# A change to a kernel

A Trainium2 kernel in raw Bass. Each change is traced through the code before it is run; then its result is given, and at the end why.

## The inputs

From the reference program:

~~~python
D_MODEL = 1024
BATCH = 1
SEQ = 512
DEPTH = 2
GRID_W = 64
CTX_LEN = 256
N_MIXERS = 4
N_MOD = 9
EPS = 1e-6
ROPE_BASE = 10000.0
Q_BLOCK = 128
NEG_INF = -1e30
D_FF = 2816
POOL_WINDOWS = (2, 4, 8, 16)
POOL_GROUPS = len(POOL_WINDOWS)
POOL_G = D_MODEL // POOL_GROUPS
DIFF_HEADS = 8
DIFF_DH = D_MODEL // (2 * DIFF_HEADS)
MLA_HEADS = 16
MLA_Q_RANK = 384
MLA_KV_RANK = 256
MLA_NOPE = 64
MLA_ROPE = 32
MLA_V = D_MODEL // MLA_HEADS
NA_HEADS = 16
NA_DH = D_MODEL // NA_HEADS
NA_KH = 8
NA_KW = 16
kernel_name = 'hybrid_interleaved_dit_ctx_prefix'
_drawn_inputs = setup_inputs
def setup_inputs(seed: int = 0) -> dict:
    key = jax.random.key(seed)
    ks = iter(jax.random.split(key, 40))
    D = D_MODEL
    def nrm(shape, s):
        return jax.random.normal(next(ks), shape, jnp.float32) * s
    def gain(shape):
        return 1.0 + nrm(shape, 0.05)
    nA, nB, nC, nD = (n_layers_of(m) for m in range(N_MIXERS))
    return {
        'x': nrm((BATCH, SEQ, D), 1.0),
        'c': nrm((BATCH, D), 1.0),
        'ctx': nrm((BATCH, CTX_LEN, D), 1.0),
        'c_ctx': nrm((D,), 1.0),
        'ada_w': nrm((DEPTH, D, N_MOD * D), 0.5 * D ** -0.5),
        'ada_b': nrm((DEPTH, N_MOD * D), 0.02),
        'norm_g': gain((DEPTH, 3, D)),
        'ffn_w_in': nrm((DEPTH, 2, D, 2 * D_FF), D ** -0.5),
        'ffn_w_out': nrm((DEPTH, 2, D_FF, D), D_FF ** -0.5),
        'pool_w': nrm((nA, POOL_GROUPS, POOL_G, POOL_G), POOL_G ** -0.5),
        'pool_b': nrm((nA, POOL_GROUPS, POOL_G), 0.02),
        'pool_scale': gain((nA, D)),
        'diff_w_qkv': nrm((nB, D, 3 * D), D ** -0.5),
        'diff_qk_g': gain((nB, 2, DIFF_DH)),
        'diff_lambda': nrm((nB, 4, DIFF_DH), 0.1),
        'diff_sub_g': gain((nB, 2 * DIFF_DH)),
        'diff_w_o': nrm((nB, D, D), D ** -0.5),
        'mla_w_dq': nrm((nC, D, MLA_Q_RANK), D ** -0.5),
        'mla_q_g': gain((nC, MLA_Q_RANK)),
        'mla_w_uq': nrm((nC, MLA_Q_RANK, MLA_HEADS * (MLA_NOPE + MLA_ROPE)), MLA_Q_RANK ** -0.5),
        'mla_w_dkv': nrm((nC, D, MLA_KV_RANK + MLA_ROPE), D ** -0.5),
        'mla_kv_g': gain((nC, MLA_KV_RANK)),
        'mla_w_ukv': nrm((nC, MLA_KV_RANK, MLA_HEADS * (MLA_NOPE + MLA_V)), MLA_KV_RANK ** -0.5),
        'mla_qk_g': gain((nC, 2, MLA_NOPE + MLA_ROPE)),
        'mla_w_o': nrm((nC, MLA_HEADS * MLA_V, D), (MLA_HEADS * MLA_V) ** -0.5),
        'na_w_qkv': nrm((nD, D, 3 * D), D ** -0.5),
        'na_qk_g': gain((nD, 2, NA_DH)),
        'na_rpb': nrm((nD, NA_HEADS, 2 * NA_KH - 1, 2 * NA_KW - 1), 0.5),
        'na_w_o': nrm((nD, D, D), D ** -0.5),
    }
def setup_inputs(seed=0):
    import zlib
    import numpy as np
    out = dict(_drawn_inputs(seed))
    spreads = {}
    factors = {'pool_b': 8.0,
     'pool_scale': 3.896,
     'diff_qk_g': 7.379,
     'diff_lambda': 3.151,
     'diff_sub_g': 5.537}
    for name, (base, spread) in spreads.items():
        noise = np.random.default_rng([zlib.crc32(name.encode()), seed]).standard_normal(out[name].shape)
        drawn = base * np.exp(spread * noise) if base else spread * noise
        out[name] = jnp.asarray(drawn.astype(out[name].dtype))
    for name, factor in factors.items():
        out[name] = (out[name] * factor).astype(out[name].dtype)
    return out
~~~

## The kernel

This version passes the check below. Parts that the changes do not touch are left out, as marked.

~~~python
from contextlib import ExitStack
import numpy as np
import concourse.bass as bass
from concourse import mybir
F32 = mybir.dt.float32
F32R = mybir.dt.float32r
BF16 = mybir.dt.bfloat16
ALU = mybir.AluOpType
ACT = mybir.ActivationFunctionType
AX = mybir.AxisListType
P = 128
D = 1024
DC = D // P
NL, NX = 512, 256
NT = NL + NX
GRID_W = 64
D_FF = 2816
FC = D_FF // P
PARTS = 2
FP = FC // PARTS
OUT_PAIRS = DC // 2
PART_PAIRS = FP + OUT_PAIRS
# ... lines 23 to 28 left out
HALO = PAD
BAND = P + 2 * HALO
HEADS = 8
DH = D // (2 * HEADS)
DV = 2 * DH
TT = NT // P
QT = NL // P
LAM_INIT = 0.8 - 0.6 * float(np.exp(-0.3 * 1))
BLKS = (1, 2)
BLK_WHOLE = 3
BLK_PARTS = {1: ((11, 6, 3, 0), (17, 5, 0, 3)),
             2: ((0, 6, 3, 8), (6, 6, 0, 11), (12, 5, 0, 17), (17, 5, 0, 22))}
BLK_AT = {1: PART_PAIRS, 2: 0}
BLK_PAIRS = {k: BLK_AT[k] + BLK_WHOLE + OUT_PAIRS * len(BLK_PARTS[k]) for k in BLKS}
HN = NT // 2
HK = DC // 2
Q = HK * P
PAIR_BLK = FFN_PAIRS + 1 + BLK_PAIRS[1]
PAIR_WO = PAIR_BLK + BLK_PAIRS[2]
PAIR_FFN = (0, FFN_PAIRS + 1, PAIR_BLK, PAIR_WO + OUT_PAIRS)
PAIR_POOL = FFN_PAIRS
PAIRS = PAIR_FFN[3] + FFN_PAIRS
C_ADA_B, C_NORM_G, C_POOL_S = 0, 72, 96
# ... lines 52 to 68 left out
SUM_LAG = 2
def beside(k, pair, lag=1):
    n = pair - lag
    if k == 3 or not 0 <= n < ADA_COUNT[k]:
        return 0
    return 1 if k == 0 and n < ADA_L0 else 2
# ... lines 75 to 78 left out
def spans(k, before, start, end, lag=1):
# ... lines 80 to 85 left out
def build(nc, x, ctx_in, c, c_ctx, ada_w, ada_b, norm_g, w_in, w_out, pool_w, pool_b, pool_scale,
          w_qkv, qk_g, lam_p, sub_g, w_o, rope, edge, ident_in, out):
    stack = ExitStack()
    with stack:
        def sb(name, shape, dt=F32, on=stack):
            return on.enter_context(nc.sbuf_tensor(name, shape, dt))
        def sem(name):
            return stack.enter_context(nc.semaphore(name))
        xT = sb("xT", [P, DC, NT])
        late = ExitStack()
        ostage = sb("ostage", [P, QT, D], F32, late)
        late.close()
        h_hi = sb("h_hi", [P, DC, NT], F32R)
        h_lo = sb("h_lo", [P, DC, NT], F32R)
        KMAX = 12
        w_raw = sb("w_raw", [P, 2, KMAX * P])
        w_hi = sb("w_hi", [P, 2, KMAX * P], F32R)
        w_lo = sb("w_lo", [P, 2, KMAX * P], F32R)
# ... lines 104 to 112 left out
        gate = sb("gate", [P, 3, 2, DC])
# ... lines 114 to 134 left out
        a_hi = sb("a_hi", [P, FP, NT], F32R, ffn)
        a_lo = sb("a_lo", [P, FP, NT], F32R, ffn)
        ffn.close()
        blk = ExitStack()
        KP = BLK_PARTS[2][0][1]
        b_hi = sb("b_hi", [P, KP, NT], F32R, blk)
        b_lo = sb("b_lo", [P, KP, NT], F32R, blk)
# ... lines 142 to 145 left out
        u_held = sb("u_held", [P, 2, HN], F32, blk)
        t_last = sb("t_last", [P, Q], F32, blk)
# ... lines 148 to 153 stand in the diff
        sums_gap = sb("sums_gap", [P, 2 * NT], F32, sums)
        sum_f32 = sb("sum_f32", [P, 4, 2, HN], F32, sums)
# ... lines 156 to 200 left out
        sq = sb("sq", [P, 2, NT])
        sqa = sb("sqa", [P, NT])
        xn = sb("xn", [P, 2, NT])
        HELD = BAND + 2 * HALO
# ... lines 205 to 208 left out
        pu = stack.enter_context(nc.psum_tensor("pu", [P, 4, 512], F32))
        pv = stack.enter_context(nc.psum_tensor("pv", [P, 4, 512], F32))
        def ps(ch, s):
            return pu[:, ch, 0:NL] if s == 0 else pu[:, 2 + ch, 0:NX]
        def wo_banks(ch, s):
            return pv[:, ch, 0:NL]
        SEG = (slice(0, NL), slice(NL, NT))
# ... lines 216 to 273 left out
        raw_ready = [sem(f"raw_ready{i}") for i in range(2)]
        hi_ready = [sem(f"hi_ready{i}") for i in range(2)]
        split_ready = [sem(f"split_ready{i}") for i in range(2)]
        unit_done = [sem(f"unit_done{i}") for i in range(2)]
        psum_used = [sem(f"psum_used{i}") for i in range(2)]
        acthi_ready = sem("acthi_ready")
        act_ready = sem("act_ready")
        sq_ready = sem("sq_ready")
        sqa_step = sem("sqa_step")
        tail_lat = sem("tail_lat")
        tail_add = sem("tail_add")
# ... lines 285 to 292 left out
        h_ready = [sem(f"h_ready{i}") for i in range(2)]
# ... lines 294 to 300 left out
        ot_done = sem("ot_done")
# ... lines 302 to 307 stand in the diff
        blk_hi = sem("blk_hi")
# ... lines 309 to 316 left out
        blk_shi = sem("blk_shi")
# ... lines 318 to 324 stand in the diff
        qsq_ready = sem("qsq_ready")
# ... lines 326 to 357 left out
        FIRST_BANK = [pu[:, 0], pu[:, 1], pv[:, 2], pv[:, 3], pu[:, 2], pu[:, 3]]
        aw = [t[:].rearrange("p a b -> p (a b)").rearrange("p (k c) -> p k c", k=DC) for t in (w_raw, w_hi, w_lo)]
# ... lines 360 to 374 left out
        def wslot(t, ch, k):
# ... lines 376 to 385 stand in the diff
            return s if i < 5 else 0
        def tiles(i, s):
            return ((0, QT), (QT, TT))[s] if i < 5 else ((0, QT // 2), (QT // 2, QT))[s]
        def sum_cols(s):
            return pv[:, s, s * NX:s * NX + 2 * TT]
        def first_at(m, c_):
# ... lines 392 to 397 stand in the diff
        NORM_K = (0, 1, 2, 0, 1, 2)
        NORM_N = (NT, NT, NT, NT, NT, NL)
        FFN_N = (NT, NT, NT, NL)
        FFN_NORM = (1, 3, 4)
        FFN_IN = (0, 2, 3, 5)
# ... lines 403 to 423 left out
        def _(sp):
            xr = x.rearrange("b (t p) d -> p (b t) d", p=P)
            cr = ctx_in.rearrange("b (t p) d -> p (b t) d", p=P)
# ... lines 427 to 432 stand in the diff
            def load_granule(k, n, layer):
                src = ada_w[layer - 1].rearrange("(b k p) (u n) -> p b k u n", p=P, b=2, n=ADA_COLS)
                u = ada_unit(k, n, layer)
                for b in range(2):
                    sp.wait_ge(ada_half[b], ADA_BASE[k] + n + 1)
                    sp.dma_start(ada_raw[:, b], src[:, b, :, u, :]).then_inc(ada_in[b], 16)
            def load_unit(ch, pair, dst, src):
                sp.wait_ge(split_ready[ch], pair + 1)
                sp.dma_start(dst, src).then_inc(raw_ready[ch], 16)
            def load_block(k):
                wi = w_in[k // 2, k % 2].rearrange("(k p) (u n) -> p k u n", p=P, n=P)
                wo = w_out[k // 2, k % 2].rearrange("(k p) (m n) -> p k m n", p=P, n=P)
                def quarters(g, f):
                    for ch, b in ((GATE, 0), (UP, 0), (UP, 1), (GATE, 1)):
                        sp.wait_ge(blk_free[2 * ch + b], g + 1)
                        sp.dma_start(raw_quarter(ch, b).rearrange("p (k c) -> p k c", k=HK),
                                     wi[:, b * HK:(b + 1) * HK, ch * FC + f, :]).then_inc(blk_in[2 * ch + b], 16)
# ... lines 450 to 456 stand in the diff
                        load_granule(k, BLK_AT[k] + f - 1, ada)
                for f0, kp, whole, g0 in BLK_PARTS[k]:
                    n = kp - whole
                    for ch in range(2):
                        sp.wait_ge(split_ready[ch], pair + 1)
                    with sp.Fori(0, n) as i:
# ... lines 463 to 472 stand in the diff
# ... lines 473 to 478 left out
                def out_pair(q, m, ada):
                    for ch in range(2):
                        load_unit(ch, PAIR_FFN[n] + q * PART_PAIRS + FP + m, wslot(w_raw, ch, FP),
                                  wo[:, q, :, 2 * m + ch, :])
                    if ada:
                        load_granule(n, q * PART_PAIRS + FP + m - 1, ada)
# ... lines 485 to 521 left out
            load_ffn(1)
# ... lines 523 to 531 stand in the diff
            sp.wait_ge(aw_split, 2 * HEADS)
# ... lines 533 to 546 left out
        def _(gp):
# ... lines 548 to 552 left out
            gp.wait_ge(const_ready, 4)
            def add(i, step, r, x0, x1):
                if adds_before(i) + step:
                    gp.wait_ge(sqa_step, adds_before(i) + step)
# ... lines 557 to 562 stand in the diff
                    if m in at:
                        at[m]()
                for s_ in range(2):
                    r = seg(i, s_)
                    gp.wait_ge(sq_ready, sq_before(i) + DC - 1 + 2 * s_)
# ... lines 568 to 590 left out
            def inv_rms_tokens(i, s_):
                t0, t1 = tiles(i, s_)
                gp.wait_ge(var_ready, 2 * i + s_ + 1)
                nc.gpsimd.tensor_tensor(rms[:, t0:t1], var[:, 1, t0:t1], nhalf[:, t0:t1], ALU.pow).then_inc(rms_ready, 1)
# ... lines 595 to 653 left out
            out_rms(HEADS - 1)
            sum_chunks(5)
# ... lines 656 to 664 stand in the diff
                act.wait_ge(ada_step, DC * (c + 1) + 1)
                act.wait_ge(ada_red, c + 1)
                act.activation(ada_parts[:, 0, :], ada_acc[:].rearrange("p s n -> p (s n)"), ACT.Copy).then_inc(part_ready, 1)
# ... lines 668 to 671 left out
            def silu_pair(pair, f, n, nxt, k, p, ada, hi_first=False, next_hi=None, to=a_hi):
                if ada[1]:
                    other_parts(k, p - SUM_LAG)
                act.wait_ge(unit_done[0], pair + 2)
                if hi_first:
                    split_hi(0, pair + 1, nxt)
# ... lines 678 to 684 stand in the diff
                        split_hi(0, pair + 1, nxt)
                if ada[0]:
# ... lines 687 to 693 stand in the diff
            def square(i, m, ch, chunk):
                n = NORM_N[i]
                if not (isinstance(m, int) and m == 0):
                    act.wait_ge(sqa_step, adds_before(i) + 2 * m - 1)
                act.activation(sq[:, ch, 0:n], xT[:, chunk, 0:n], ACT.Square).then_inc(sq_ready, 1)
            def square_out(i, pair, m):
                for ch in range(2):
                    act.wait_ge(psum_used[ch], pair + 2)
                    square(i, m, ch, 2 * m + ch if isinstance(m, int) else bass.ds(2 * m + ch, 1))
            def square_tail(i, s_, ch):
# ... lines 704 to 712 stand in the diff
                square_tail(i, 1, 0)
            def tail_rest(i):
                next_hi(i, 1)
# ... lines 716 to 731 stand in the diff
                    if k in BLKS and q:
# ... lines 733 to 735 left out
                    p0 = q * PART_PAIRS
# ... lines 737 to 749 left out
                    def out_pair(m, nxt_, ada):
                        p = p0 + FP + m
                        if ada[1]:
                            other_parts(k, p - SUM_LAG)
                        for ch in range(2):
                            if nxt_:
                                split_hi(ch, PAIR_FFN[k] + p + 1, nxt_)
                            if ada[0] and ch == 0:
                                first_part(k, p - 1)
                        if squares:
                            square_out(FFN_NORM[k], PAIR_FFN[k] + p, m)
# ... lines 761 to 832 left out
            def block_act(k):
                p0, z = BLK_AT[k], BLKS.index(k)
                b, parts = PAIR_FFN[k] + p0, BLK_PARTS[k]
                for f in range(BLK_WHOLE):
# ... lines 837 to 843 stand in the diff
                    block_pair_act(g0, whole, True, None, (z + 1) * int(whole > 0))
                    with act.Fori(1, n - 1) as i:
# ... lines 846 to 851 left out
                    def out_pair(m, ahead=False):
                        for ch in range(2):
                            if ahead:
                                block_ahead_hi(g0 + n, pair + OUT_PAIRS, ch)
                            else:
# ... lines 857 to 874 stand in the diff
                act.wait_ge(xn_ready[s_], DC * i + j + 1)
                act.activation(h_hi[:, j, r], xn[:, j % 2, r], ACT.Identity,
# ... lines 877 to 958 left out
            def weights_hi(g, i):
                for b in range(2):
                    act.wait_ge(ta_done, 2 * (QT * g + i) + b + 2)
# ... lines 962 to 968 stand in the diff
                act.wait_ge(oT_ready, g + 2)
                act.wait_ge(ors_done, g + 1)
                act.activation(ob[:], oT[:, bass.ds(g, 1), :].rearrange("p o q -> p (o q)"), ACT.Square).then_inc(osq_ready, 1)
# ... lines 972 to 974 left out
            def attn_act(h, do_a, do_b, do_c):
# ... lines 976 to 978 left out
# ... lines 979 to 992 stand in the diff
# ... lines 993 to 1076 left out
        def _(pe):
            def chunk(ch, j, k, x_hi, x_lo, n, banks=ps):
                hi, lo = wslot(w_hi, ch, k), wslot(w_lo, ch, k)
# ... lines 1080 to 1084 left out
            def chunk_seg(i_, ch, s_, j, k, x_hi, x_lo):
                hi, lo = wslot(w_hi, ch, k), wslot(w_lo, ch, k)
                for i, (w, r) in enumerate(((hi, x_hi), (hi, x_lo), (lo, x_hi))):
                    last = pe.matmul(tail_bank(i_, ch, s_), w[:, j, :], r[:, j, seg(i_, s_)], start=(j == 0 and i == 0),
                                     stop=(j == k - 1 and i == 2))
# ... lines 1090 to 1097 stand in the diff
                    for j in range(k):
                        last = chunk_seg(i, ch, 0, j, k, x_hi, x_lo)
                    last.then_inc(tail_lat, 1)
                sums_most(i, 0)
                for j in range(k):
                    if j == k // 2 - 1:
                        sums_last(i, 0)
                    last = chunk_seg(i, 0, 1, j, k, x_hi, x_lo)
                last.then_inc(unit_done[0], 1)
# ... lines 1107 to 1112 stand in the diff
                    pe.wait_ge(split_ready[ch], b + 2)
                    pe.wait_ge(psum_used[ch], b + 1)
                    for j in range(4):
                        pe.wait_ge(h_ready[0], DC * i + j + 1)
# ... lines 1117 to 1183 left out
                    def out_pair(m, ada, wait_mod=0, amid=None):
                        for ch in range(2):
                            if ch and amid:
                                amid()
                            unit(ch, b + FP + m, FP, lambda j: a_hi[:, j], lambda j: a_lo[:, j], n,
                                 acts=k * FC + q * FP + FP)
                        if wait_mod:
                            pe.wait_ge(mod_step, wait_mod)
                        if ada:
                            reduce_granule(k, q * PART_PAIRS + FP + m - SUM_LAG, ada)
# ... lines 1194 to 1206 left out
            def block_pe(k):
# ... lines 1208 to 1249 left out
                p0, z = BLK_AT[k], BLKS.index(k)
# ... lines 1251 to 1257 stand in the diff
                    ada = beside(k, p0 + f, SUM_LAG)
# ... lines 1259 to 1261 left out
                for f0, kp, whole, g0 in BLK_PARTS[k]:
# ... lines 1263 to 1270 left out
                    pe.wait_ge(blk_u, 5 * (g0 + n - 1) + C12 + 1)
# ... lines 1272 to 1288 stand in the diff
                last.then_inc(var_done, 1)
            def spread(i, s_):
                t0, t1 = tiles(i, s_)
                pe.wait_ge(rms_ready, 2 * i + s_ + 1)
                for t in range(t0, t1):
                    last = pe.matmul(pv[:, s_, (t - t0) * P:(t - t0 + 1) * P], rms[:, t:t + 1].broadcast_to((P, P)), ident[:],
                                     start=True, stop=True)
                last.then_inc(rs_done, 1)
# ... lines 1297 to 1319 left out
            def project_first():
                def tokens(s_, j):
                    pe.wait_ge(h_ready[s_], 4 * DC + j + 1)
# ... lines 1323 to 1334 stand in the diff
                    tokens(0, j)
# ... lines 1336 to 1344 left out
            def project(h, t, j0=0, j1=DC, ahead=False):
                at = 0 if t < QT else DV
# ... lines 1347 to 1573 left out
        def _(dve):
            def split_lo(ch, pair, k):
# ... lines 1576 to 1581 stand in the diff
                for i in range(DC // 2):
# ... lines 1583 to 1723 left out
            def block_dve(k):
                p0, gk, parts = BLK_AT[k], 2 * (k % 2), BLK_PARTS[k]
                b, c0 = PAIR_FFN[k] + p0, k * FC
                for f in range(BLK_WHOLE):
                    if f:
                        block_sums(k, f - 1)
                    ahead = None
# ... lines 1731 to 1737 stand in the diff
                    n, at = kp - whole, c0 + f0 + whole
                    block_pair_dve(g0, whole, at, True, None, (BLKS.index(k) + 1) * int(whole > 0))
                    with dve.Fori(1, n - 1) as i:
                        block_pair_dve(g0 + i, whole + i, at + i, False, None)
                    block_pair_dve(g0 + n - 1, kp - 1, at + n - 1, False, (pair, kp))
                    block_c21(g0 + n - 1)
# ... lines 1744 to 1753 stand in the diff
                        for ch in range(2):
# ... lines 1755 to 1757 left out
            def mul_pair(k, pair, count, f, n, nxt, granule=None, next_lo=None, to=(a_hi, a_lo)):
                if granule is not None:
# ... lines 1760 to 1766 stand in the diff
                dve.wait_ge(unit_done[1], pair + 2)
                dve.wait_ge(psum_used[0], pair + 2)
                dve.wait_ge(act_ready, count + 1)
                for s in range(2 if n == NT else 1):
                    last = dve.tensor_tensor(prod[:, SEG[s]], ps(1, s), sil[:, SEG[s]], ALU.mult)
# ... lines 1772 to 1778 stand in the diff
                                  ALU.subtract).then_inc(act_ready, 1)
            def add_out(ch, pair, m, gk, n, banks=ps):
                dve.wait_ge(unit_done[ch], pair + 2)
                for s in range(2 if n == NT else 1):
                    last = dve.scalar_tensor_tensor(xT[:, m, SEG[s]], banks(ch, s), gate[:, gk, s, m],
                                                    xT[:, m, SEG[s]], ALU.mult, ALU.add)
                last.then_inc(psum_used[ch], 1)
            def ffn_dve(k, nxt):
                n, gk = FFN_N[k], 2 * (k % 2)
# ... lines 1788 to 1821 left out
            def out_pair(k, q, b, m, chunks, gk, n, nxt, ada):
                if ada:
                    half_granule(k, q * PART_PAIRS + FP + m - 1, 0)
                    half_granule(k, q * PART_PAIRS + FP + m - 1, 1)
                for ch in range(2):
                    add_out(ch, b + FP + m, chunks[ch], gk, n)
                    if nxt:
                        split_lo(ch, b + FP + m + 1, nxt)
            def tail_chunk(i, s_, ch):
# ... lines 1831 to 1841 stand in the diff
                norm_rms(i, 0)
                tail_chunk(i, 1, 0)
                norm_seg(i, 0, {0: lambda: next_lo(0), 1: lambda: tail_chunk(i, 1, 1), 2: lambda: next_lo(1),
                                5: lambda: norm_rms(i, 1)})
            def norm_rms(i, s_):
                t0, t1 = tiles(i, s_)
                n = 2 * (i - 1) + s_ + 1
                dve.wait_ge(var_done, n)
                dve.tensor_scalar(var[:, 0, t0:t1], sum_cols(s_)[:, t0:t1], 1.0 / D, EPS, ALU.mult, ALU.add).then_inc(var_part, 1)
                dve.wait_ge(var_part, n)
                dve.scalar_tensor_tensor(var[:, 1, t0:t1], sum_cols(s_)[:, TT + t0:TT + t1], 1.0 / D, var[:, 0, t0:t1], ALU.mult,
                                         ALU.add).then_inc(var_ready, 1)
# ... lines 1854 to 1866 left out
            def norm_seg(i, s_, at):
                norm_scale(i, s_, 0)
                for j in range(DC):
                    if j + 1 < DC:
                        norm_scale(i, s_, j + 1)
                    norm_lo(i, s_, j)
                    if j in at:
                        at[j]()
# ... lines 1875 to 1983 left out
            def combine(step, g, i):
# ... lines 1985 to 1989 left out
                dve.wait_ge(ta_done, 2 * n + 1)
# ... lines 1991 to 2000 stand in the diff
                dve.tensor_scalar(ovar[:], pu[:, 3, 0:QT], 1.0 / DV, EPS, ALU.mult, ALU.add).then_inc(ovar_ready, 1)
# ... lines 2002 to 2116 left out
# ... lines 2117 to 2126 stand in the diff
            dve.tensor_tensor(nlam[:], lam_s[:, 3:4], lam_s[:, 2:3], ALU.subtract).then_inc(lam_step, 1)
            dve.wait_ge(lam_step, 4)
            dve.tensor_scalar(nlam[:], nlam[:], -LAM_INIT, None, ALU.add).then_inc(lam_step, 1)
# ... lines 2130 to 2180 left out
~~~

## The check

Each version is built for the chip and then run in the instruction-level simulator with its race detector on. The run must end, and the outputs must be finite and agree with the reference within bounds. A version can fail by a data race, a semaphore race, a deadlock, NaN or inf, wrong values, a read of memory that it has not written, or a refusal by the build. The simulator fills memory that was never written with NaN and refuses most reads of bytes that still belong to an earlier tile.

## Change 1, to the kernel above

~~~diff
--- before.py
+++ after.py
@@ -148,6 +148,18 @@
         wx_hi = sb("wx_hi", [P, Q], F32R, blk)
         wx_lo = sb("wx_lo", [P, Q], F32R, blk)
         blk.close()
+        ahead = ExitStack()
+        ahead_skip = sb("ahead_skip", [P, 2 * KP * NT + HK * HN], F32, ahead)
+        next_raw = sb("next_raw", [P, 2, DC * P], F32, ahead)
+        next_w_hi = sb("next_w_hi", [P, 2, DC * P], F32R, ahead)
+        next_w_lo = sb("next_w_lo", [P, 2, DC * P], F32R, ahead)
+        ahead.close()
+        head = ExitStack()
+        head_skip = sb("head_skip", [P, 2 * KP * NT], F32, head)
+        head_raw = sb("head_raw", [P, DC, 3 * DV], F32, head)
+        head_hi = sb("head_hi", [P, DC, 3 * DV], F32R, head)
+        head_lo = sb("head_lo", [P, DC, 3 * DV], F32R, head)
+        head.close()
         sums = ExitStack()
         sums_skip = sb("sums_skip", [P, 4 * NT], F32, sums)
         s4_f32 = sb("s4_f32", [P, HK, HN], F32, sums)
@@ -302,6 +314,9 @@
         o_early = sem("o_early")
         o_late = [sem(f"o_late{i}") for i in range(2)]
         out_done = sem("out_done")
+        last_in = [sem(f"last_in{i}") for i in range(2)]
+        next_in = [sem(f"next_in{i}") for i in range(2)]
+        head_in = sem("head_in")
         blk_in = [sem(f"blk_in{i}") for i in range(4)]
         blk_free = [sem(f"blk_free{i}") for i in range(4)]
         blk_t = sem("blk_t")
@@ -318,7 +333,6 @@
         blk_h = sem("blk_h")
         aw_ready = sem("aw_ready")
         aw_hi = sem("aw_hi")
-        aw_half = sem("aw_half")
         aw_split = sem("aw_split")
         qkv_done = sem("qkv_done")
         qkv_out = sem("qkv_out")
@@ -376,10 +390,21 @@
             return t[:, ch, 0:k * P].rearrange("p (k c) -> p k c", k=k)
         POOL_NORM = 2
         TAILS = (1, 3, 4, 5)
+        WIDE = (3, 4)
+        def wide_before(i):
+            return sum(w < i for w in WIDE)
+        def wide_pair(i, c):
+            return tail_pair(i) - 1 + c // 2
+        def wide_bank(c, s):
+            return pu[:, c, SEG[0]] if s == 0 else pv[:, 3, c * NX:(c + 1) * NX] if c < 2 else pu[:, c, 0:NX]
+        def last_slot(t, ch, k):
+            return t[:, ch, KMAX // 2 * P:(KMAX // 2 + k) * P]
         def sq_before(i):
-            return (DC + 2) * (i - 1) + (6 if i > POOL_NORM else 0)
+            return (DC + 2) * (i - 1) + (6 if i > POOL_NORM else 0) + 2 * wide_before(i)
         def adds_before(i):
-            return (DC - 1) * (i - 1) + (5 if i > POOL_NORM else 0)
+            return (DC - 1) * (i - 1) + (5 if i > POOL_NORM else 0) + 2 * wide_before(i)
+        def lat_before(i):
+            return 2 * TAILS.index(i) + 2 * wide_before(i)
         def seg(i, s):
             return (SEG if i < 5 else HALF)[s]
         def mod_seg(i, s):
@@ -392,6 +417,8 @@
             return (2 * m + c_) * P
         def tail_bank(i, ch, s):
             return ps(ch, s) if i < 5 else pu[:, ch, HALF[s]]
+        def wide_k(i):
+            return BLK_PARTS[WIDE.index(i) + 1][-1][1]
         def tail_pair(i):
             return (PAIR_WO + OUT_PAIRS if i == 5 else PAIR_FFN[TAILS.index(i) + 1] - int(i == 1)  if i < 4 else PAIR_WO) - 1
         NORM_LAYER = (0, 0, 0, 1, 1, 1)
@@ -427,6 +454,7 @@
             for t in range(TT):
                 sp.dma_start(xstage[:, t, :], xr[:, t] if t < QT else cr[:, t - QT]).then_inc(in_x[t], 16)
             first = ada_w[0].rearrange("(k p) (m n) -> p k m n", p=P, m=N_MOD)
+            wq = w_qkv[0].rearrange("(k p) (j h c) -> p k j h c", p=P, j=3, h=HEADS)
             def load_first(g):
                 for m in range(2):
                     sp.dma_start(first_raw[:, g, :, m, :], first[:, :, m, 2 * g * P:2 * (g + 1) * P]).then_inc(first_in[g], 16)
@@ -450,7 +478,8 @@
                 pair = PAIR_FFN[k] + BLK_AT[k]
                 for f in range(BLK_WHOLE):
                     for ch in range(2):
-                        load_unit(ch, pair, wslot(w_raw, ch, DC), wi[:, :, ch * FC + BLK_PARTS[k][0][0] + f, :])
+                        if BLK_AT[k] + f:
+                            load_unit(ch, pair, wslot(w_raw, ch, DC), wi[:, :, ch * FC + BLK_PARTS[k][0][0] + f, :])
                     pair += 1
                     ada = beside(k, BLK_AT[k] + f)
                     if ada:
@@ -463,10 +492,23 @@
                         quarters(g0 + i, f0 + whole + i)
                     for c in range(4):
                         sp.wait_ge(blk_free[c], g0 + n + 1)
-                    with sp.Fori(0, OUT_PAIRS) as m:
+                    last = f0 + kp == FC
+                    with sp.Fori(0, OUT_PAIRS - int(last)) as m:
                         for ch in range(2):
                             load_unit(ch, pair + m, wslot(w_raw, ch, kp), wo[:, f0:f0 + kp, 2 * m + ch, :])
                     pair += OUT_PAIRS
+                    if last:
+                        for ch in range(2):
+                            sp.dma_start(last_slot(w_raw, ch, kp).rearrange("p (k c) -> p k c", k=kp),
+                                         wo[:, f0:f0 + kp, DC - 2 + ch, :]).then_inc(last_in[ch], 16)
+                if k == 1:
+                    first = w_in[1, 0].rearrange("(k p) (u n) -> p k u n", p=P, n=P)
+                    for ch in range(2):
+                        sp.dma_start(next_raw[:, ch, :].rearrange("p (k c) -> p k c", k=DC),
+                                     first[:, :, ch * FC, :]).then_inc(next_in[ch], 16)
+                else:
+                    for j in range(3):
+                        sp.dma_start(head_raw[:, :, j * DV:(j + 1) * DV], wq[:, :, j, 0, :]).then_inc(head_in, 16)
             def load_ffn(n):
                 wi = w_in[n // 2, n % 2].rearrange("(k p) (u n) -> p k u n", p=P, n=P)
                 wo = w_out[n // 2, n % 2].rearrange("(q k p) (m n) -> p q k m n", p=P, q=PARTS, n=P)
@@ -523,9 +565,8 @@
             load_block(2)
             for ch in range(2):
                 sp.wait_ge(split_ready[ch], PAIR_WO + 1)
-            wq = w_qkv[0].rearrange("(k p) (j h c) -> p k j h c", p=P, j=3, h=HEADS)
-            for h in range(HEADS):
-                if h:
+            for h in range(1, HEADS):
+                if h > 1:
                     sp.wait_ge(aw_split, 2 * h)
                 for j in range(3):
                     sp.dma_start(aw[0][:, :, j * DV:(j + 1) * DV], wq[:, :, j, h, :]).then_inc(aw_ready, 16)
@@ -557,6 +598,17 @@
                 nc.gpsimd.tensor_tensor(sqa[:, r], x0, x1, ALU.add).then_inc(sqa_step, 1)
             def sum_chunks(i, at={}):
                 n = NORM_N[i]
+                if i in WIDE:
+                    for m in range(1, DC - 4):
+                        gp.wait_ge(sq_ready, sq_before(i) + m + 1)
+                        add(i, m - 1, slice(0, n), (sqa if m > 1 else sq[:, 0, :])[:, 0:n], sq[:, m % 2, 0:n])
+                    for s_ in range(2):
+                        r = SEG[s_]
+                        for m in range(DC - 4, DC - 1):
+                            gp.wait_ge(sq_ready, sq_before(i) + 4 * s_ + m + 1)
+                            add(i, 3 * s_ + m - 1, r, sqa[:, r], sq[:, m % 2, r])
+                        inv_rms_tokens(i, s_)
+                    return
                 for m in range(1, DC - 2):
                     gp.wait_ge(sq_ready, sq_before(i) + m + 1)
                     add(i, m - 1, slice(0, n), (sqa if m > 1 else sq[:, 0, :])[:, 0:n], sq[:, m % 2, 0:n])
@@ -656,9 +708,9 @@
             granule_rests(3)
         @block.scalar
         def _(act):
-            def split_hi(ch, pair, k):
+            def split_hi(ch, pair, k, after=None):
                 act.wait_ge(raw_ready[ch], 16 * (pair + 1))
-                act.wait_ge(unit_done[ch], pair + 1)
+                act.wait_ge(unit_done[ch], pair + 1 if after is None else after)
                 act.activation(w_hi[:, ch, 0:k * P], w_raw[:, ch, 0:k * P], ACT.Copy).then_inc(hi_ready[ch], 1)
             def first_part(k, n):
                 c = ADA_BASE[k] + n
@@ -678,7 +730,7 @@
                 for s in range(2 if n == NT else 1):
                     i = act.activation(sil[:, SEG[s]], ps(0, s), ACT.Silu)
                 i.then_inc(psum_used[0], 1)
-                if not hi_first:
+                if not hi_first and nxt:
                     if next_hi:
                         next_hi(0)
                     else:
@@ -687,7 +739,7 @@
                     first_part(k, p - 1)
                 if next_hi:
                     next_hi(1)
-                else:
+                elif nxt:
                     split_hi(1, pair + 1, nxt)
                 act.wait_ge(psum_used[1], pair + 2)
                 act.activation(to[:, f, 0:n], prod[:, 0:n], ACT.Copy).then_inc(acthi_ready, 1)
@@ -704,9 +756,37 @@
                 act.wait_ge(sqa_step, adds_before(i) + DC - 3)
                 r = seg(i, s_)
                 act.activation(sq[:, ch, r], xT[:, DC - 2 + ch, r], ACT.Square).then_inc(sq_ready, 1)
+            def wide_hi(i, m):
+                for ch in range(2):
+                    split_hi(ch, wide_pair(i, 0), wide_k(i))
+                    act.wait_ge(last_in[ch], 16 * (WIDE.index(i) + 1))
+                    act.activation(last_slot(w_hi, ch, wide_k(i)), last_slot(w_raw, ch, wide_k(i)), ACT.Copy).then_inc(hi_ready[ch], 1)
+                    act.sem_inc(raw_ready[ch], 16)
+                square_out(i, wide_pair(i, 0) - 1, m)
+                if i == WIDE[0]:
+                    for ch in range(2):
+                        act.wait_ge(next_in[ch], 16)
+                        act.activation(next_w_hi[:, ch, :], next_raw[:, ch, :], ACT.Copy).then_inc(hi_ready[ch], 1)
+                        act.sem_inc(raw_ready[ch], 16)
+                else:
+                    act.wait_ge(head_in, 48)
+                    for b in range(2):
+                        half_w_hi(b, head_hi, head_raw)
+            def wide_square(i, s_, c):
+                if s_ == 0:
+                    act.wait_ge(tail_add, lat_before(i) + c + 1)
+                else:
+                    act.wait_ge(psum_used[c % 2], wide_pair(i, c) + 2)
+                act.wait_ge(sqa_step, adds_before(i) + (3 if c < 2 else 3 * s_ + c + 2))
+                act.activation(sq[:, c % 2, SEG[s_]], xT[:, DC - 4 + c, SEG[s_]], ACT.Square).then_inc(sq_ready, 1)
+            def wide_act(i):
+                for c in range(4):
+                    wide_square(i, 0, c)
+                for c in range(2):
+                    wide_square(i, 1, c)
             def tail_act(i):
                 for ch in range(2):
-                    act.wait_ge(tail_add, 2 * TAILS.index(i) + ch + 1)
+                    act.wait_ge(tail_add, lat_before(i) + ch + 1)
                     square_tail(i, 0, ch)
                 next_hi(i, 0)
                 act.wait_ge(psum_used[0], tail_pair(i) + 2)
@@ -716,16 +796,10 @@
                 act.wait_ge(psum_used[1], tail_pair(i) + 2)
                 square_tail(i, 1, 1)
             def next_hi(i, ch):
-                if i == 4:
-                    if ch == 0:
-                        act.wait_ge(aw_ready, 48)
-                    act.wait_ge(unit_done[ch], PAIR_WO + 1)
-                    half_w_hi(ch)
-                else:
-                    split_hi(ch, tail_pair(i) + 1, DC)
-            def half_w_hi(b):
+                split_hi(ch, tail_pair(i) + 1, DC)
+            def half_w_hi(b, hi=aw[1], raw=aw[0]):
                 k = slice(b * DC // 2, (b + 1) * DC // 2)
-                act.activation(aw[1][:, k, :], aw[0][:, k, :], ACT.Copy).then_inc(aw_hi, 1)
+                act.activation(hi[:, k, :], raw[:, k, :], ACT.Copy).then_inc(aw_hi, 1)
             def ffn_act(k, nxt):
                 n = FFN_N[k]
                 for q in range(PARTS):
@@ -837,7 +911,7 @@
                     if f:
                         block_sums_hi(z, f - 1)
                     ahead = (lambda ch: block_ahead_hi(parts[0][3], b + BLK_WHOLE, ch)) if f == BLK_WHOLE - 1 else None
-                    silu_pair(b + f, f, NT, DC, k, p0 + f, [beside(k, p0 + f, lag) for lag in (1, SUM_LAG)], p0 + f == 0, ahead, b_hi)
+                    silu_pair(b + f, f, NT, DC if p0 + f else None, k, p0 + f, [beside(k, p0 + f, lag) for lag in (1, SUM_LAG)], False, ahead, b_hi)
                 pair = b + BLK_WHOLE
                 for f0, kp, whole, g0 in parts:
                     n = kp - whole
@@ -857,18 +931,25 @@
                                 split_hi(ch, pair + m + 1, kp)
                         if last:
                             square_out(FFN_NORM[k], pair + m, m)
-                    with act.Fori(0, OUT_PAIRS - 1) as m:
-                        out_pair(m)
                     if last:
-                        tail_act(FFN_NORM[k])
+                        out_pair(0)
+                        wide_hi(FFN_NORM[k], 1)
+                        wide_act(FFN_NORM[k])
                     else:
+                        with act.Fori(0, OUT_PAIRS - 1) as m:
+                            out_pair(m)
                         out_pair(OUT_PAIRS - 1, True)
                     pair += OUT_PAIRS
             def norm_act(i):
                 for s_ in range(2):
                     for j in range(DC):
                         norm_hi(i, s_, j)
-                        if s_ == 0 and j == 1 and i in TAILS:
+                        if i in WIDE:
+                            if s_ == 0 and j in (2, 3):
+                                wide_square(i, 1, j)
+                            if i == WIDE[0] and s_ == 1 and j in (3, 5):
+                                split_hi(j // 2 - 1, tail_pair(i) + 2, DC, tail_pair(i) + 2)
+                        elif s_ == 0 and j == 1:
                             tail_rest(i)
             def norm_hi(i, s_, j):
                 r, sh = seg(i, s_), 3 * NORM_K[i] * DC + j
@@ -962,7 +1043,7 @@
                     act.activation(aT_hi[:, 3 * b:3 * b + 3, i * P:(i + 1) * P],
                                    pv[:, 2 + b, 0:3 * P].rearrange("p (k q) -> p k q", k=3), ACT.Copy).then_inc(ta_hi, 1)
             def head_w_hi(h):
-                act.wait_ge(aw_ready, 48 * (h + 1))
+                act.wait_ge(aw_ready, 48 * h)
                 for b in range(2):
                     half_w_hi(b)
             def out_square(g):
@@ -979,14 +1060,14 @@
                 if not do_a:
                     out_hi(2)
                 if isinstance(h, int) and h == 0:
-                    act.wait_ge(aw_ready, 96)
-                    act.wait_ge(aw_half, 1)
+                    act.wait_ge(aw_ready, 48)
+                    act.wait_ge(unit_done[0], PAIR_WO + 1)
                     half_w_hi(0)
                 for s in range(TT):
                     if do_a:
                         project_act(h, s)
                     if isinstance(h, int) and h == 0 and s == 1:
-                        act.wait_ge(qkv_done, TT)
+                        act.wait_ge(unit_done[1], PAIR_WO + 1)
                         half_w_hi(1)
                     if do_b and 1 <= s <= QT:
                         weights_hi(g, s - 1)
@@ -1090,8 +1171,7 @@
                 return last
             def tail_pe(i):
                 pair = tail_pair(i)
-                k, x_hi, x_lo = {3: (BLK_PARTS[1][-1][1], b_hi, b_lo), 4: (BLK_PARTS[2][-1][1], b_hi, b_lo),
-                                 5: (DC, h_hi, h_lo)}.get(i, (FP, a_hi, a_lo))
+                k, x_hi, x_lo = (DC, h_hi, h_lo) if i == 5 else (FP, a_hi, a_lo)
                 for ch in range(2):
                     pe.wait_ge(split_ready[ch], pair + 2)
                     pe.wait_ge(psum_used[ch], pair + 1)
@@ -1107,6 +1187,60 @@
                 spread(i, 0)
                 for j in range(k):
                     last = chunk_seg(i, 1, 1, j, k, x_hi, x_lo)
+                last.then_inc(unit_done[1], 1)
+            def wide_unit(i, c, s_, amid=None):
+                k, ch = wide_k(i), c % 2
+                hi, lo = (last_slot(w, ch, k).rearrange("p (k c) -> p k c", k=k) if c >= 2 else wslot(w, ch, k) for w in (w_hi, w_lo))
+                for j in range(k):
+                    if amid and j == k - 2:
+                        amid()
+                    for n, (w, x_) in enumerate(((hi, b_hi), (hi, b_lo), (lo, b_hi))):
+                        last = pe.matmul(wide_bank(c, s_), w[:, j, :], x_[:, j, SEG[s_]], start=(j == 0 and n == 0),
+                                         stop=(j == k - 1 and n == 2))
+                last.then_inc(unit_done[ch] if s_ else tail_lat, 1)
+            def wide_pe(i):
+                for c in range(4):
+                    pe.wait_ge(split_ready[c % 2], wide_pair(i, c) + 2)
+                    if c < 2:
+                        pe.wait_ge(psum_used[c], wide_pair(i, 0) + 1)
+                    wide_unit(i, c, 0)
+                wide_unit(i, 0, 1, lambda: sums_most(i, 0))
+                sums_last(i, 0)
+                wide_unit(i, 1, 1)
+                spread(i, 0)
+                for c in range(2, 4):
+                    pe.wait_ge(tail_add, lat_before(i) + c + 1)
+                    wide_unit(i, c, 1)
+            def first_ahead(i, b):
+                hi, lo = ([w[:, ch, :].rearrange("p (k c) -> p k c", k=DC) for ch in range(2)] for w in (next_w_hi, next_w_lo))
+                def one(ch, s_, j):
+                    for n, (w, x_) in enumerate(((hi, h_hi), (hi, h_lo), (lo, h_hi))):
+                        last = pe.matmul(ps(ch, s_), w[ch][:, j, :], x_[:, j, SEG[s_]], start=(j == 0 and n == 0),
+                                         stop=(j == DC - 1 and n == 2))
+                    return last
+                for ch in range(2):
+                    pe.wait_ge(split_ready[ch], b + 2)
+                pe.wait_ge(tail_add, lat_before(i) + 2)
+                for j in range(DC):
+                    pe.wait_ge(h_ready[0], DC * i + j + 1)
+                    for ch in range(2):
+                        one(ch, 0, j)
+                    if j == DC // 2 - 1:
+                        sums_most(i, 1)
+                        sums_last(i, 1)
+                    if j == DC - 2:
+                        spread(i, 1)
+                for ch in range(2):
+                    pe.wait_ge(psum_used[ch], b + 1)
+                late = DC // 2
+                for j in range(DC + late):
+                    if j < DC:
+                        pe.wait_ge(h_ready[1], DC * i + j + 1)
+                        last = one(0, 1, j)
+                        if j == DC - 1:
+                            last.then_inc(unit_done[0], 1)
+                    if j >= late:
+                        last = one(1, 1, j - late)
                 last.then_inc(unit_done[1], 1)
             def first_unit(i, b, late_ctx):
                 for ch in range(2):
@@ -1251,7 +1385,7 @@
                 b = PAIR_FFN[k] + p0
                 for f in range(BLK_WHOLE):
                     if p0 + f == 0:
-                        first_unit(FFN_IN[k], b, True)
+                        first_ahead(FFN_IN[k], b)
                         continue
                     for ch in range(2):
                         unit(ch, b + f, DC, lambda j: h_hi[:, j], lambda j: h_lo[:, j], NT)
@@ -1272,17 +1406,17 @@
                     out_unit(0, 0)
                     pe.wait_ge(blk_u, 5 * (g0 + n - 1) + C21 + 1)
                     out_unit(1, 0)
-                    with pe.Fori(1, OUT_PAIRS - int(last)) as m:
+                    with pe.Fori(1, OUT_PAIRS - 2 * int(last)) as m:
                         for ch in range(2):
                             out_unit(ch, m)
                     pair += OUT_PAIRS
-                tail_pe(FFN_NORM[k])
+                wide_pe(FFN_NORM[k])
             def sums_most(i, s_):
-                pe.wait_ge(sqa_step, adds_before(i) + (6 + 6 * s_ if i == POOL_NORM else 6 + s_))
+                pe.wait_ge(sqa_step, adds_before(i) + (6 + 6 * s_ if i == POOL_NORM else 6 + 3 * s_ if i in WIDE else 6 + s_))
                 for t in range(*tiles(i, s_)):
                     pe.matmul(sum_cols(s_)[:, t:t + 1], sqa[:, t * P:(t + 1) * P], ones[:, 0:1], start=True, stop=True)
             def sums_last(i, s_):
-                pe.wait_ge(sq_ready, sq_before(i) + (8 + 8 * s_ if i == POOL_NORM else 8 + 2 * s_))
+                pe.wait_ge(sq_ready, sq_before(i) + (8 + 8 * s_ if i == POOL_NORM else 8 + 4 * s_ if i in WIDE else 8 + 2 * s_))
                 for t in range(*tiles(i, s_)):
                     last = pe.matmul(sum_cols(s_)[:, TT + t:TT + t + 1], sq[:, 1, t * P:(t + 1) * P], ones[:, 0:1],
                                      start=True, stop=True)
@@ -1323,12 +1457,12 @@
                     for t in range(*tiles(4, s_)):
                         at = 0 if t < QT else DV
                         for i, (x_, w_) in enumerate(((h_hi, 1), (h_hi, 2), (h_lo, 1))):
-                            last = pe.matmul(FIRST_BANK[t][:, at:3 * DV], x_[:, j, t * P:(t + 1) * P], aw[w_][:, j, at:],
+                            last = pe.matmul(FIRST_BANK[t][:, at:3 * DV], x_[:, j, t * P:(t + 1) * P], (head_raw, head_hi, head_lo)[w_][:, j, at:],
                                              start=(j == 0 and i == 0), stop=(j == DC - 1 and i == 2))
                         if j == DC - 1:
                             last.then_inc(qkv_done, 1)
-                    if s_ == 1 and j == DC // 2 - 1:
-                        last.then_inc(aw_half, 1)
+                for ch in range(2):
+                    pe.wait_ge(psum_used[ch], PAIR_WO)
                 for j in range(DC):
                     if j % (DC // 2) == 0:
                         pe.wait_ge(aw_split, 1 + j // (DC // 2))
@@ -1576,6 +1710,14 @@
                 dve.wait_ge(hi_ready[ch], pair + 1)
                 dve.tensor_tensor(w_lo[:, ch, 0:k * P], w_raw[:, ch, 0:k * P], w_hi[:, ch, 0:k * P].bitcast(F32),
                                   ALU.subtract).then_inc(split_ready[ch], 1)
+            def last_lo(ch, pair, k):
+                dve.wait_ge(hi_ready[ch], pair + 1)
+                dve.tensor_tensor(last_slot(w_lo, ch, k), last_slot(w_raw, ch, k), last_slot(w_hi, ch, k).bitcast(F32),
+                                  ALU.subtract).then_inc(split_ready[ch], 1)
+            def next_lo(ch, pair):
+                dve.wait_ge(hi_ready[ch], pair + 1)
+                dve.tensor_tensor(next_w_lo[:, ch, :], next_raw[:, ch, :], next_w_hi[:, ch, :].bitcast(F32),
+                                  ALU.subtract).then_inc(split_ready[ch], 1)
             def half_granule(k, n, b):
                 c = ADA_BASE[k] + n
                 dve.wait_ge(ada_in[b], 16 * (c + 1))
@@ -1731,7 +1873,7 @@
                     if f == BLK_WHOLE - 1:
                         dve.wait_ge(ada_red, ADA_BASE[k] + ADA_COUNT[k] + 1)
                         ahead = lambda ch: block_ahead_lo(parts[0][3], ch)
-                    mul_pair(k, b + f, c0 + parts[0][0] + f, f, NT, DC,
+                    mul_pair(k, b + f, c0 + parts[0][0] + f, f, NT, DC if p0 + f else None,
                              BLK_AT[k] + f - 1 if beside(k, p0 + f) else None, ahead, (b_hi, b_lo))
                 pair = b + BLK_WHOLE
                 for f0, kp, whole, g0 in parts:
@@ -1744,10 +1886,18 @@
                     block_act_lo(g0 + n - 1, kp - 1, at + n - 1, 0)
                     block_prod(g0 + n - 1, 1)
                     block_act_lo(g0 + n - 1, kp - 1, at + n - 1, 1)
-                    with dve.Fori(0, OUT_PAIRS - 1) as m:
-                        for ch in range(2):
-                            add_out(ch, pair + m, bass.ds(2 * m + ch, 1), gk, NT)
-                            split_lo(ch, pair + m + 1, kp)
+                    if f0 + kp == FC:
+                        for m in range(2):
+                            for ch in range(2):
+                                add_out(ch, pair + m, slice(2 * m + ch, 2 * m + ch + 1), gk, NT)
+                                split_lo(ch, pair + m + 1, kp)
+                                if m:
+                                    last_lo(ch, pair + OUT_PAIRS - 1, kp)
+                    else:
+                        with dve.Fori(0, OUT_PAIRS - 1) as m:
+                            for ch in range(2):
+                                add_out(ch, pair + m, bass.ds(2 * m + ch, 1), gk, NT)
+                                split_lo(ch, pair + m + 1, kp)
                     if k == 1 and whole:
                         second_mods()
                     if f0 + kp < FC:
@@ -1760,7 +1910,7 @@
                     half_granule(k, granule, 0)
                 if next_lo:
                     next_lo(0)
-                else:
+                elif nxt:
                     split_lo(0, pair + 1, nxt)
                 if granule is not None:
                     half_granule(k, granule, 1)
@@ -1772,7 +1922,7 @@
                 last.then_inc(psum_used[1], 1)
                 if next_lo:
                     next_lo(1)
-                else:
+                elif nxt:
                     split_lo(1, pair + 1, nxt)
                 dve.wait_ge(acthi_ready, count + 1)
                 dve.tensor_tensor(to[1][:, f, 0:n], prod[:, 0:n], to[0][:, f, 0:n].bitcast(F32),
@@ -1831,11 +1981,28 @@
                 n, pair, r, m = TAILS.index(i), tail_pair(i), seg(i, s_), DC - 2 + ch
                 gk, gs = (0, 2, 0, 1)[n], mod_seg(i, s_)
                 if s_ == 0:
-                    dve.wait_ge(tail_lat, 2 * n + ch + 1)
+                    dve.wait_ge(tail_lat, lat_before(i) + ch + 1)
                 else:
                     dve.wait_ge(unit_done[ch], pair + 2)
                 dve.scalar_tensor_tensor(xT[:, m, r], tail_bank(i, ch, s_), gate[:, gk, gs, m:m + 1], xT[:, m, r], ALU.mult,
                                          ALU.add).then_inc(tail_add if s_ == 0 else psum_used[ch], 1)
+            def wide_chunk(i, s_, c):
+                m, r, gk = DC - 4 + c, SEG[s_], (2, 0)[WIDE.index(i)]
+                if s_ == 0:
+                    dve.wait_ge(tail_lat, lat_before(i) + c + 1)
+                else:
+                    dve.wait_ge(unit_done[c % 2], wide_pair(i, c) + 2)
+                dve.scalar_tensor_tensor(xT[:, m, r], wide_bank(c, s_), gate[:, gk, s_, m:m + 1], xT[:, m, r], ALU.mult,
+                                         ALU.add).then_inc(psum_used[c % 2] if s_ else tail_add, 1)
+            def wide_dve(i, ahead_lo):
+                for b in range(2):
+                    ahead_lo(b)
+                for c in range(4):
+                    wide_chunk(i, 0, c)
+                norm_rms(i, 0)
+                for c in range(2):
+                    wide_chunk(i, 1, c)
+                norm_seg(i, 0, {1: lambda: wide_chunk(i, 1, 2), 2: lambda: wide_chunk(i, 1, 3), 5: lambda: norm_rms(i, 1)})
             def tail_dve(i, next_lo):
                 for ch in range(2):
                     tail_chunk(i, 0, ch)
@@ -1991,10 +2158,10 @@
                 dve.scalar_tensor_tensor(a[:], e[:, i % 2, 0, :], rz[:, 0:1], e[:, i % 2, 1, :], ALU.mult,
                                          ALU.add).then_inc(a_ready, 1)
                 dve.wait_ge(a_ready, n + 3)
-            def head_w_lo(h, b):
+            def head_w_lo(h, b, of=aw):
                 dve.wait_ge(aw_hi, 2 * h + b + 1)
                 k = slice(b * DC // 2, (b + 1) * DC // 2)
-                dve.tensor_tensor(aw[2][:, k, :], aw[0][:, k, :], aw[1].bitcast(F32)[:, k, :],
+                dve.tensor_tensor(of[2][:, k, :], of[0][:, k, :], of[1][:, k, :].bitcast(F32),
                                   ALU.subtract).then_inc(aw_split, 1)
             def out_var(g):
                 dve.wait_ge(ostat_done, g + 1)
@@ -2117,10 +2284,12 @@
             dve.tensor_scalar(subg[:], par[:, 1, C_SUB_G:C_SUB_G + 1], 1.0 - LAM_INIT, None, ALU.mult)
             pool_dve()
             ffn_dve(1, DC)
-            tail_dve(3, lambda ch: split_lo(ch, tail_pair(3) + 1, DC))
+            wide_dve(3, lambda ch: next_lo(ch, tail_pair(3) + 1))
             norm_seg(3, 1, {})
+            for ch in range(2):
+                split_lo(ch, tail_pair(3) + 2, DC)
             block_dve(2)
-            tail_dve(4, lambda b: head_w_lo(0, b))
+            wide_dve(4, lambda b: head_w_lo(0, b, (head_raw, head_hi, head_lo)))
             norm_seg(4, 1, {})
             attn_dve(0, True, False, False)
             dve.wait_ge(lam_step, 3)
~~~

### Trace

1. Hunks in order.
   - Overlays `ahead` (skip 10752 words, then three 2048-word tensors) and `head` (skip 9216, then three 3072-word tensors) are added.
   - Semaphores `last_in`, `next_in`, `head_in` are added and `aw_half` goes.
   - Helpers `wide_*`, `last_slot` and `lat_before` are added, and the sq and add counts grow by 2 per wide norm.
   - SP: the last out pair goes to the upper half of `w_raw`. Block 2's first unit goes to `next_raw`, and head 0 to `head_raw`.
   - GpSimd: `sum_chunks` gets a wide branch.
   - ACT: `wide_hi`, `wide_square`, `wide_act`; the `norm_act` conditions and `aw_ready` counts change.
   - PE: `wide_unit`, `wide_pe`, `first_ahead`; `project_first` reads `head_*`.
   - DVE: `last_lo`, `next_lo`, `wide_chunk`, `wide_dve`.

2. Space. `ahead` ends at 10752+6144 = 16896 words, equal to `a_hi` plus `a_lo` (2·11·768 = 16896). `head` ends at 9216+9216 = 18432 words, 6144 B more. The attention overlay (lines 156-200) is left out, so neither the total nor its aliasing with `head_*` can be formed.

3. Pair numbers for the last part (p to p+3). `tail_pair` = p+3, so `wide_pair` is p+2 for c = 0,1 and p+3 for c = 2,3. SP loads p, p+1, p+2. ACT runs `out_pair(0)` (split p+1), then `wide_hi` (split p+2). The last slot raises `hi_ready` to p+4, and `last_lo(ch, pair + OUT_PAIRS - 1, kp)` waits for p+4. These agree. PE's `Fori(1, 2)` leaves chunks 4..7 to `wide_pe`.

4. Does `last_slot` overwrite something live? It covers words 768 to 768+128k, k=5, so up to 1408 of 1536. The out units use 0:640. SP issues it after `split_ready >= p+3`, when older splits of 1024-word units are done. The later `w_hi` rewrite, `split_hi(..., tail_pair(i) + 2, DC, tail_pair(i) + 2)`, waits until c=2 or c=3 of segment 1 has raised `unit_done` to tail_pair+2. That line keeps the slot intact.

5. Can `raw_ready` be met by the wrong increment, now that `act.sem_inc(raw_ready[ch], 16)` mixes with DMAs? In norm 3, with b = tail_pair+1, the next DMA waits `split_ready >= b+2`, which needs `next_lo`. Its completion may overlap ACT's own increment. The next waiter is ACT, for 16·(b+2), the full sum of all of them, and ACT's increments precede it in its program. No smaller set meets it.

6. Squares: 4 full, 4 for segment 0, 4 for segment 1, so 12 = DC+2+2. Adds: 3+3+3 = 9 = DC-1+2. GpSimd waits 2,3,4; 5,6,7; 9,10,11. Reuse of `sq`: c=2 in segment 0 waits for 4 adds, c=3 for 5; segment 1 waits for 7 and 8. Each overwritten half has been added by then. `sums_last` waits 8 and 12, `sums_most` 6 and 9, and they match.

7. Is there a cycle through `inv_rms_tokens(i, 0)`, which now precedes the segment 1 adds? It needs `var_ready`, hence `sums_last(i,0)`, hence sq 8 and adds 6, none from segment 1. ACT's c=2 square in segment 1 sits after norm j=2. DVE runs `wide_chunk(1,2)` at j=1 and `wide_chunk(1,3)` at j=2. In norm 3 PE's segment 1 sums come at j=3, and DVE reads their result at j=5. The chain moves forward.

8. PSUM, segment 0: chunks 0..3 go to `pu` 0..3. PE first waits `psum_used[0]` and `[1]` for p+3, before c=2 touches `pu` 2. Segment 1, c=2,3 reuse `pu` 2,3 after `tail_add` c+1. `first_ahead` reuses `pu` 0,1 after `tail_add` +2, and `pu` 2,3 after `psum_used >= b+1`. Each reuse has a wait for the DVE read.

9. PSUM, segment 1, c=0,1: `pv[:, 3, c * NX:(c + 1) * NX]`. Columns 0:256 and 256:512 of fp32 are bytes 0-1023 and 1024-2047 of one 2 KiB bank, on all quadrants. PE runs `wide_unit(i, 0, 1, ...)`, raises `unit_done[0]`, then runs `sums_last(i, 0)` and `wide_unit(i, 1, 1)`. DVE, after `norm_rms(i, 0)`, runs `wide_chunk(i, 1, 0)`, which waits only `unit_done[0] >= p+4` and reads columns 0:256. What keeps PE out of bank 3 during that read?

10. Between the two units PE waits only inside `sums_last` (sq 8). Those squares depend on segment 0 adds (`tail_add`), not on the DVE read of `pv` 3. The first PE wait reached after DVE's segment 1 chunks begin is `spread(i, 0)` on `rms_ready`, after the second unit. So 15 matmuls of 256 columns into bank 3 may run while VectorE reads that bank. `norm_rms` needs only `var_done` and two tiny instructions, so the overlap is likely. The Trainium skill's page on PSUM says that a TensorE write and a VectorE read in one bank × quadrant collide even at disjoint columns, and that the guard must go by bank.

11. Does the unchanged tail do likewise? For i=5 both halves share `pu[:, ch]`. There `sums_most(i, 0)` stands before the ch 0 second half, needing the sixth add, hence chunk 6's square and its `tail_add`. `sums_last` (sq 8) stands before the ch 1 second half, ordering chunk 7's read. Those reads are ordered before the writes, so the new pattern is weaker.

12. The flag side is harmless: `start` of c=1 clears bank bits after c=0's accumulation has stopped, and data stays. With byte-granular tracking alone the results would be right.

13. Head 0: `head_in` 48, `aw_hi` 1,2, `aw_split` 1,2; head 1 waits `aw_ready` 48 and `unit_done >= PAIR_WO+1` per half (words 0:1536 are ch 0). `project_first` waits `psum_used >= PAIR_WO` before using `pv` 3, which is exact for c=0,1. It reads `head_raw` only through indices 1 and 2, that is, `head_hi` and `head_lo`.

14. `norm_act` loses `i in TAILS`. A call with i = 0 or 2 would reach `TAILS.index` and raise during the build. The callers are left out, so this stays open, as does any `at` argument ignored by the wide `sum_chunks`.

15. Weighing. Counts, weight slots and queue order close. Open on hidden lines are the `norm_act` callers and the `head_*` aliasing. The printed fault is the unordered pair in `pv` bank 3: PE writing c=1 against DVE reading c=0, first met in norm 3. Byte ranges are disjoint, so it fails only if banks are checked, as the check's stated class suggests. The forecast is a PSUM bank conflict, with moderate confidence.

Verdict before the run: it fails with a data race (chance of passing: 45 in 100).

### Result

The version failed with a data race.

~~~text
PsumBankConflict: PSUM bank conflict (core 0): DVE READ(pv) and the earlier PE WRITE(pv) both use PSUM bank 7, partitions 0-31, and nothing orders them: the earlier instruction is PE instruction #7369 and engine DVE is only synchronized with PE instructions through #7354.
Prior Instruction I-8581 :  PE Matmult out=[dt.float32@pv_set+1792:[[2048, 128], [1, 256]]] in=[dt.float32r@b_hi_set+3584:[[4608, 128], [1, 256]], dt.float32r@w_lo_set+2048:[[3072, 128], [1, 128]]] start_tensor_calc=False stop_tensor_calc=True tile_size=(128, 128) tile_position=(0, 0)  update:S[unit_done1]++1
Current Instruction I-15011 : DVE TensorScalarPtr wait:S[unit_done0]>=57 out=[dt.float32@xT_set+3584:[[6144, 128], [1, 256]]] in=[dt.float32@pv_set+1536:[[2048, 128], [1, 256]], dt.float32@gate_set+44:[[48, 128], [1, 1]], dt.float32@xT_set+3584:[[6144, 128], [1, 256]]] op0=AluOpType.mult reverse0=False op1=AluOpType.add reverse1=False apply_transpose=False is_tensor_scalar_addr=False is_scalar_tensor_tensor=True is_tensor_tensor_scan=False negate_second_output=False  update:S[psum_used0]++1
~~~

## Trying a fix

Steps 9 and 10 found this fault. PE's `unit_done1` write at `pv_set+1792` is c=1; DVE's read at `pv_set+1536`, behind `unit_done0>=57`, is c=0. That read must also wait for c=1's `unit_done[1]`; PE waits later for both `psum_used` counts.

~~~diff
--- before.py
+++ after.py
@@ -1993,4 +1993,6 @@
                 else:
                     dve.wait_ge(unit_done[c % 2], wide_pair(i, c) + 2)
+                    if c == 0:
+                        dve.wait_ge(unit_done[1], wide_pair(i, 1) + 2)
                 dve.scalar_tensor_tensor(xT[:, m, r], wide_bank(c, s_), gate[:, gk, s_, m:m + 1], xT[:, m, r], ALU.mult,
                                          ALU.add).then_inc(psum_used[c % 2] if s_ else tail_add, 1)
~~~

Both segment 1 writes to `pv` bank 3 now precede either DVE read, in norms 3 and 4. No count or allocation changes. PE reaches c=1's increment without waiting for DVE's c=0 segment 1 addition, so the wait closes no cycle. Later increments follow the counted one in PE order. The remaining risk is a fault the early stop hid, above all around `head_raw` and its left-out overlay neighbours in norm 4. Chance of passing: 74 in 100.

The patched version passed the check.

The run bears out the cause and the cure, in the simulator only, as the patched version was not run on a chip. The added wait orders the first second-segment read after both writes into the shared bank. It gives up the overlap of that DVE addition with PE's second unit and keeps the rest of the change. A `psum_used[0]` wait in `wide_pe` before `wide_unit(i, 1, 1)` would be another place, holding PE instead.

## Why change 1 failed

The Trainium skill's page on PSUM decides the case: a TensorE write and a VectorE read in one bank × quadrant collide even at disjoint columns. It measured error 1004 and wrong reads for such overlaps, so a chip would be harmed when the accesses coincide. Before the change, `tail_bank` kept the two channels' second segments of these norms in separate banks, `pu` 2 and 3.

The trace in hindsight. The forecast was right, and steps 9 and 10 decided it. The message's two PE instruction numbers differ by 15, the matmul count of step 10.

Step 13 is loose in "reads `head_raw` only through indices 1 and 2": `w_` is only 1 or 2, which select `head_hi` and `head_lo`, so that matmul never reads `head_raw`. Nothing else depended on it.

The first result settles step 15's doubt whether banks are checked. The patched version passes with the same `norm_act`, `at` argument and `head_*` overlay, which closes the doubts of steps 2 and 14 for the simulator. Those doubts rested on left-out lines.

To carry over. When a change packs two matmul outputs into one PSUM bank and quadrant, check that every VectorE or ScalarE access to either output is ordered against every matmul of the other; disjoint columns and a wait on the accessed output's own semaphore do not suffice.
